# A change to a kernel

A Trainium2 kernel in Tile. Each change is traced through the code before it is run; then its result is given, and at the end why.

## The inputs

From the reference program:

~~~python
D_MODEL = 1024
BATCH = 1
SEQ = 512
DEPTH = 2
HEAD_DIM = 64
A_HEADS = 4
DILATED_PATTERNS = ((128, 1), (512, 4), (2048, 16))
WIN_BLOCK = 64
B_HEADS = 8
MLA_Q_LORA = 384
MLA_KV_LORA = 256
MLA_NOPE = 64
MLA_ROPE = 32
MLA_V = 64
ROPE_THETA = 10000.0
C_HEADS = 4
DIFF_QK = 32
DIFF_V = 64
D_FF = 2816
QUERY_BLOCK = 128
EPS = 1e-6
NEG_INF = -1e30
A_COLS = 3 * A_HEADS * HEAD_DIM
B_COLS = MLA_Q_LORA + MLA_KV_LORA + MLA_ROPE
C_COLS = 2 * (C_HEADS * 2 * DIFF_QK) + C_HEADS * DIFF_V
N_IN = A_COLS + B_COLS + C_COLS
D_MIX = A_HEADS * HEAD_DIM + B_HEADS * MLA_V + C_HEADS * DIFF_V
kernel_name = "hybrid_dilated_mla_diff_macaron_encoder"
_drawn_inputs = setup_inputs
def setup_inputs(seed: int = 0) -> dict:
    key = jax.random.key(seed)
    ks = iter(jax.random.split(key, 32))
    f32 = jnp.float32
    def dense(shape, fan_in):
        return jax.random.normal(next(ks), shape, f32) * (fan_in ** -0.5)
    def gain(shape):
        return 1.0 + 0.02 * jax.random.normal(next(ks), shape, f32)
    return {
        "x": jax.random.normal(next(ks), (BATCH, SEQ, D_MODEL), f32),
        "positions": jnp.broadcast_to(jnp.arange(SEQ, dtype=jnp.int32), (BATCH, SEQ)),
        "ffn1_norm": gain((DEPTH, D_MODEL)),
        "ffn1_w_gate": dense((DEPTH, D_MODEL, D_FF), D_MODEL),
        "ffn1_w_up": dense((DEPTH, D_MODEL, D_FF), D_MODEL),
        "ffn1_w_down": dense((DEPTH, D_FF, D_MODEL), D_FF),
        "mix_norm": gain((DEPTH, D_MODEL)),
        "w_in": dense((DEPTH, D_MODEL, N_IN), D_MODEL),
        "mla_q_norm": gain((DEPTH, MLA_Q_LORA)),
        "mla_w_uq": dense((DEPTH, MLA_Q_LORA, B_HEADS * (MLA_NOPE + MLA_ROPE)), MLA_Q_LORA),
        "mla_kv_norm": gain((DEPTH, MLA_KV_LORA)),
        "mla_w_ukv": dense((DEPTH, MLA_KV_LORA, B_HEADS * (MLA_NOPE + MLA_V)), MLA_KV_LORA),
        "diff_lambda_q1": 0.1 * jax.random.normal(next(ks), (DEPTH, DIFF_QK), f32),
        "diff_lambda_k1": 0.1 * jax.random.normal(next(ks), (DEPTH, DIFF_QK), f32),
        "diff_lambda_q2": 0.1 * jax.random.normal(next(ks), (DEPTH, DIFF_QK), f32),
        "diff_lambda_k2": 0.1 * jax.random.normal(next(ks), (DEPTH, DIFF_QK), f32),
        "diff_head_norm": gain((DEPTH, DIFF_V)),
        "w_out": dense((DEPTH, D_MIX, D_MODEL), D_MIX),
        "ffn2_norm": gain((DEPTH, D_MODEL)),
        "ffn2_w_gate": dense((DEPTH, D_MODEL, D_FF), D_MODEL),
        "ffn2_w_up": dense((DEPTH, D_MODEL, D_FF), D_MODEL),
        "ffn2_w_down": dense((DEPTH, D_FF, D_MODEL), D_FF),
        "final_norm": gain((D_MODEL,)),
    }
def setup_inputs(seed=0):
    import zlib
    import numpy as np
    out = dict(_drawn_inputs(seed))
    spreads = {}
    factors = {'ffn1_norm': 4.17,
     'mix_norm': 2.944,
     'mla_q_norm': 8.0,
     'mla_kv_norm': 8.0,
     'diff_lambda_k2': 4.032,
     'diff_head_norm': 5.375,
     'ffn2_norm': 5.408,
     'final_norm': 2.741}
    for name, (base, spread) in spreads.items():
        noise = np.random.default_rng([zlib.crc32(name.encode()), seed]).standard_normal(out[name].shape)
        drawn = base * np.exp(spread * noise) if base else spread * noise
        out[name] = __import__('jax').numpy.asarray(drawn.astype(out[name].dtype))
    for name, factor in factors.items():
        out[name] = (out[name] * factor).astype(out[name].dtype)
    return out
~~~

## The kernel

This version passes the check below.

~~~python
import math
from contextlib import ExitStack
from functools import partial
import numpy as np
import concourse.bass as bass
import concourse.tile as tile
from concourse import mybir
F32 = mybir.dt.float32
F32R = mybir.dt.float32r
I32 = mybir.dt.int32
AF = mybir.ActivationFunctionType
ALU = mybir.AluOpType
AX = mybir.AxisListType
P = 128
D = 1024
S = 512
DEPTH = 2
DFF = 2816
KD = D // P
QC = S // P
NJ = DFF // P
HJ = NJ // 2
EPS = 1e-6
A_SLOPE = [2.0 ** -(2 * i + 1) for i in range(4)]
C_SLOPE = [2.0 ** -(2 * i + 2) for i in range(4)]
BIG = 3.0e38
G_F1, G_MIX, G_F2, G_FIN, G_Q, G_KV, G_DH = 0, 16, 32, 48, 56, 62, 66
NG = 68
C_ID, C_BONES, C_ONES, C_INV, C_SGN, C_CSC, C_ASC = 0, 128, 256, 384, 385, 386, 388
NCONST = 390
class Kern:
    def __init__(self, ctx, tc, io, out):
        self.tc = tc
        self.nc = tc.nc
        self.io = io
        self.out = out
        pool = lambda name, bufs, **kw: ctx.enter_context(tc.tile_pool(name=name, bufs=bufs, **kw))
        self.keep = pool("keep", 1)
        self.slots = pool("slots", 44)
        self.big = pool("big", 7)
        self.wraw = pool("wraw", 3)
        self.whi = pool("whi", 3)
        self.wlo = pool("wlo", 3)
        self.small = pool("small", 12)
        self.dram = pool("dram", 1, space=bass.MemoryType.DRAM)
        self.psum = pool("psum", 8, space=bass.MemoryType.PSUM)
        self.n = 0
        self.nd, self.ba = [], [[] for _ in range(4)]
    def name(self, s):
        self.n += 1
        return f"{s}_{self.n}"
    def slot(self, s, dt=F32, parts=P):
        return self.slots.tile([parts, S], dt, tag="s", name=self.name(s))
    def pair(self, s):
        return self.slot(s + "h", F32R), self.slot(s + "l", F32R)
    def bigt(self, s, shape, dt=F32):
        return self.big.tile(shape, dt, tag="b", name=self.name(s))
    def ps(self, s):
        return self.psum.tile([P, S], F32, tag="ps", name=self.name(s))
    def col(self, s, n=1):
        return self.small.tile([P, n], F32, tag=f"c{n}", name=self.name(s))
    def stream(self, blocks):
        self.blocks = blocks
        self.loaded = {}
        self.halves = {}
        self.nload = self.nsplit = self.nget = 0
        self.advance()
    def advance(self):
        nc = self.nc
        while self.nload < len(self.blocks) and self.nload < self.nget + 3:
            src = self.blocks[self.nload]
            t = self.wraw.tile(list(src.shape), F32, tag="w", name=self.name("wr"))
            nc.sync.dma_start(t, src)
            self.loaded[self.nload] = t
            self.nload += 1
        while self.nsplit < self.nload and self.nsplit < self.nget + 2:
            t = self.loaded.pop(self.nsplit)
            hi = self.whi.tile(list(t.shape), F32R, tag="w", name=self.name("wh"))
            lo = self.wlo.tile(list(t.shape), F32R, tag="w", name=self.name("wl"))
            nc.scalar.copy(hi, t)
            nc.vector.tensor_tensor(lo, t, hi.bitcast(F32), ALU.subtract)
            self.halves[self.nsplit] = (hi, lo)
            self.nsplit += 1
    def weight(self):
        self.advance()
        w = self.halves.pop(self.nget)
        self.nget += 1
        return w
    def mm3(self, ps, a, b, first, last):
        mm = self.nc.tensor.matmul
        mm(ps, a[0], b[0], start=first, stop=False)
        mm(ps, a[0], b[1], start=False, stop=False)
        mm(ps, a[1], b[0], start=False, stop=last)
    def split(self, src, s, scale=None):
        hi, lo = self.pair(s)
        nc = self.nc
        if scale is None:
            nc.scalar.copy(hi, src)
            nc.vector.tensor_tensor(lo, src, hi.bitcast(F32), ALU.subtract)
        else:
            nc.scalar.activation(hi, src, AF.Copy, scale=scale)
            nc.vector.scalar_tensor_tensor(lo, src, scale, hi.bitcast(F32), ALU.mult, ALU.subtract)
        return hi, lo
    class Norm:
        pass
    def norm_chunk(self, nm, src, gain):
        nc = self.nc
        if gain is not None:
            nm.xg.append(self.split(src, "xg", gain))
        sq = self.slot("sq")
        nc.scalar.activation(sq, src, AF.Square)
        if nm.acc is None:
            nm.acc = sq
        else:
            nc.gpsimd.tensor_tensor(nm.acc, nm.acc, sq, ALU.add)
    def new_norm(self):
        nm = Kern.Norm()
        nm.xg, nm.acc, nm.r = [], None, None
        return nm
    def rstd(self, acc, ones, dim, keep=None):
        nc = self.nc
        s = self.split(acc, "ss")
        ps = self.ps("ssq")
        nc.tensor.matmul(ps, ones, s[0], start=True, stop=False)
        nc.tensor.matmul(ps, ones, s[1], start=False, stop=True)
        v = self.slot("var")
        nc.vector.tensor_scalar(v, ps, 1.0 / dim, EPS, ALU.mult, ALU.add)
        y = self.slot("y")
        nc.scalar.activation(y, v, AF.Ln)
        nc.scalar.activation(y, y, AF.Exp, scale=-0.5)
        t = self.slot("nt")
        nc.vector.tensor_tensor(t, y, y, ALU.mult)
        nc.vector.tensor_tensor(t, t, v, ALU.mult)
        nc.vector.tensor_scalar(t, t, -0.5, 1.5, ALU.mult, ALU.add)
        r = self.slot("r")
        nc.vector.tensor_tensor(r, t, y, ALU.mult)
        return r
    def rcol(self, r):
        nc = self.nc
        ps = self.ps("rc")
        for t in range(QC):
            nc.tensor.transpose(ps[:, t * P:(t + 1) * P], r[:, t * P:(t + 1) * P], self.ident)
        c = self.col("rcol", 4)
        nc.vector.tensor_copy(c, ps.rearrange("p (t c) -> p t c", t=QC)[:, :, 0])
        return c
    def setup(self):
        nc, io, keep = self.nc, self.io, self.keep
        self.x = []
        self.gains = keep.tile([P, NG], F32, name="gains")
        nc.scalar.dma_start(self.gains, io["gains"])
        for k in range(KD):
            t = keep.tile([P, S], F32, name=f"x{k}")
            nc.scalar.dma_start(t, io["xT"][:, k, :])
            self.x.append(t)
        cst = keep.tile([P, NCONST], F32, name="cst")
        nc.scalar.dma_start(cst, io["consts"])
        self.ident = cst[:, C_ID:C_ID + P]
        self.cst = cst
        rep = keep.tile([P, 256], F32R, name="rep")
        nc.vector.tensor_copy(rep, cst[:, C_BONES:C_BONES + 256])
        self.bones = rep[:, 0:P]
        self.ones = rep[:, P:2 * P]
    def setup_angles(self):
        nc, io, keep = self.nc, self.io, self.keep
        cst = self.cst
        self.posr = keep.tile([P, S], I32, name="posr")
        nc.sync.dma_start(self.posr, io["pos"].partition_broadcast(P))
        self.posc = keep.tile([P, QC], I32, name="posc")
        nc.sync.dma_start(self.posc, io["posc"])
        ang = self.slot("ang")
        nc.vector.tensor_copy(ang, self.posr)
        nc.vector.tensor_scalar(ang, ang, cst[:, C_INV:C_INV + 1], None, ALU.mult)
        kk = self.slot("kk")
        magic = 1.5 * 2.0 ** 23
        nc.vector.tensor_scalar(kk, ang, 1.0 / (2 * math.pi), magic, ALU.mult, ALU.add)
        nc.vector.tensor_scalar(kk, kk, magic, None, ALU.subtract)
        c1 = 6.28125
        c2 = float(np.float32(np.floor((2 * math.pi - c1) * 2.0 ** 21) / 2.0 ** 21))
        c3 = 2 * math.pi - c1 - c2
        for c in (c1, c2, c3):
            nc.vector.scalar_tensor_tensor(ang, kk, -c, ang, ALU.mult, ALU.add)
        lim = 3.1415925
        nc.vector.tensor_scalar(ang, ang, lim, -lim, ALU.min, ALU.max)
        self.sinT = keep.tile([P, S], F32, name="sinT")
        self.cosT = keep.tile([P, S], F32, name="cosT")
        nc.scalar.activation(self.sinT, ang, AF.Sin)
        nc.vector.tensor_scalar(self.sinT, self.sinT, cst[:, C_SGN:C_SGN + 1], None, ALU.mult)
        nc.scalar.activation(kk, ang, AF.Sin, scale=0.5)
        nc.vector.tensor_tensor(kk, kk, kk, ALU.mult)
        nc.vector.tensor_scalar(self.cosT, kk, -2.0, 1.0, ALU.mult, ALU.add)
    def setup_bias(self, q):
        nc = self.nc
        d, f, nd = self.slot("di", I32), self.slot("df"), self.slot("nd")
        nc.gpsimd.tensor_tensor(d, self.posr, self.posc[:, q:q + 1].broadcast_to([P, S]), ALU.subtract)
        nc.vector.tensor_copy(f, d)
        nc.vector.scalar_tensor_tensor(nd, f, -1.0, f, ALU.mult, ALU.min)
        t = self.dram.tile([P, S], F32, name=f"nd{q}")
        nc.gpsimd.dma_start(t, nd)
        self.nd.append(t)
        for h in range(4):
            b = self.slot("bi")
            nc.gpsimd.dma_start(b, self.io["lncm"][h, :, q, :])
            nc.gpsimd.tensor_tensor(b, b, nd, ALU.add)
            t = self.dram.tile([P, S], F32, name=f"ba{h}_{q}")
            nc.gpsimd.dma_start(t, b)
            self.ba[h].append(t)
    def ffn_blocks(self, l, f):
        out = []
        for h in range(2):
            for j in range(HJ):
                for g in range(2):
                    out.append(self.io["wgu"][l, f, h * HJ + j, :, g])
            for m in range(KD):
                out.append(self.io["wdn"][l, f, h, m, :, 0:6])
                out.append(self.io["wdn"][l, f, h, m, :, 6:11])
        return out
    def ffn(self, nm, done, tasks=()):
        nc = self.nc
        r = rh = None
        tasks = list(tasks)
        for half in range(2):
            hh = [self.bigt("hh", [P, 4, S], F32R) for _ in range(3)]
            hl = [self.bigt("hl", [P, 4, S], F32R) for _ in range(3)]
            for j in range(HJ):
                pss = []
                for g in range(2):
                    w = self.weight()
                    ps = self.ps("gu")
                    for k in range(KD):
                        self.mm3(ps, (w[0][:, k, :], w[1][:, k, :]), nm.xg[k], k == 0, k == KD - 1)
                    pss.append(ps)
                    if r is None:
                        nc.scalar.preload_act_table_set("natural_log_exp_and_others")
                        r = self.rstd(nm.acc, self.ones, D)
                        rh = self.slot("rh")
                        nc.vector.tensor_scalar(rh, r, 0.5, None, ALU.mult)
                if tasks and j % 2:
                    tasks.pop(0)()
                t1 = self.slot("t1")
                nc.vector.tensor_tensor(t1, pss[0], r, ALU.mult)
                nc.scalar.activation(t1, t1, AF.Silu)
                nc.vector.tensor_tensor(t1, pss[1], t1, ALU.mult)
                a, b = j // 4, j % 4
                nc.scalar.copy(hh[a][:, b, :], t1)
                nc.vector.tensor_tensor(hl[a][:, b, :], t1, hh[a][:, b, :].bitcast(F32), ALU.subtract)
            if half == 1:
                nm.xg = None
            for m in range(KD):
                ps = self.ps("dn")
                for c in range(2):
                    w = self.weight()
                    for i in range(6 - c):
                        k = 6 * c + i
                        a, b = k // 4, k % 4
                        self.mm3(ps, (w[0][:, i, :], w[1][:, i, :]), (hh[a][:, b, :], hl[a][:, b, :]),
                                 k == 0, k == HJ - 1)
                t = self.slot("dt")
                nc.vector.tensor_tensor(t, ps, rh, ALU.mult)
                nc.vector.tensor_tensor(self.x[m], self.x[m], t, ALU.add)
                if half == 1:
                    done(m)
    def scores(self, q, k, rows, qc):
        ps = self.ps("sc")
        c = slice(qc * P, (qc + 1) * P)
        self.mm3(ps, (q[0][rows, c], q[1][rows, c]), (k[0][rows, :], k[1][rows, :]), True, True)
        return ps
    def biased_max(self, ps, bias, scale):
        p, nm = self.slot("p"), self.col("nm")
        self.nc.vector.tensor_tensor_reduce(p, ps, bias, -scale, BIG, ALU.add, ALU.min, accum_out=nm)
        return p, p, nm, -1.0
    def plain_max(self, ps):
        nm = self.col("nm")
        self.nc.vector.tensor_reduce(nm, ps, AX.X, ALU.max, negate=True)
        return None, ps, nm, 1.0
    def exp(self, e):
        p, src, nm, scale = e
        if p is None:
            p = self.slot("p")
        s = self.col("s")
        self.nc.scalar.activation(p, src, AF.Exp, bias=nm, scale=scale, accum_out=s)
        return p, s
    def new_pt(self):
        return (self.bigt("pth", [P, QC, S], F32R), self.bigt("ptl", [P, QC, S], F32R))
    def turn(self, u, pt):
        nc = self.nc
        ps = self.ps("tr")
        for k in range(QC):
            c = slice(k * P, (k + 1) * P)
            nc.tensor.transpose(ps[:, c], u["p"][:, c], self.ident)
        c = slice(u["qc"] * P, (u["qc"] + 1) * P)
        u["t"] = (pt[0][:, :, c], pt[1][:, :, c], ps.rearrange("p (k c) -> p k c", k=QC))
    def turned_hi(self, u):
        hi, lo, src = u["t"]
        self.nc.scalar.copy(hi, src)
    def turned_lo(self, u):
        hi, lo, src = u["t"]
        self.nc.vector.tensor_tensor(lo, src, hi.bitcast(F32), ALU.subtract)
    def weigh(self, v, par, pt, o, odd):
        nc = self.nc
        ps = self.ps("av")
        c = slice(odd * P, (odd + 1) * P)
        for k in range(QC):
            nc.tensor.matmul(ps, v[:, par, k, c], pt[0][:, k, :], start=(k == 0), stop=False)
            nc.tensor.matmul(ps, v[:, par, k, c], pt[1][:, k, :], start=False, stop=(k == QC - 1))
        mine, other = (slice(64, 128), slice(0, 64)) if odd else (slice(0, 64), slice(64, 128))
        nc.scalar.copy(o[mine, :], ps[other, :])
        nc.vector.tensor_tensor(o[mine, :], ps[mine, :], o[mine, :], ALU.add)
    def put_v(self, v, par0, npar, kc, ps, rc):
        nc = self.nc
        src = ps.rearrange("p (a e c) -> p a e c", e=2, c=64)
        dst = v[:, par0:par0 + npar, kc, :].rearrange("p a (f c) -> p a f c", f=4)
        hi = dst[:, :, 0:4:3, :]
        lo = dst[:, :, 1:3, :]
        nc.scalar.activation(hi, src, AF.Copy, scale=rc)
        for e in range(2):
            nc.vector.scalar_tensor_tensor(lo[:, :, e, :], src[:, :, e, :], rc, hi[:, :, e, :].bitcast(F32),
                                           ALU.mult, ALU.subtract)
    def mix_blocks(self, l):
        io = self.io
        out = [io["wf"][l, t] for t in range(4)]
        out += [io["wv"][l, :, 2 * i:2 * i + 2] for i in range(4)]
        out += [io["wf"][l, t] for t in range(4, 13)]
        out += [io["wkpe"][l]]
        out += [io["wkvv"][l]]
        out += [io["wuq"][l, :, 4:6], io["wkvn"][l], io["wuq"][l, :, 0:2], io["wuq"][l, :, 2:4]]
        out += [io["wo"][l, m] for m in range(KD)]
        return out
    def project(self, nm, r, scale=None):
        nc = self.nc
        w = self.weight()
        ps = self.ps("pj")
        for k in range(KD):
            self.mm3(ps, (w[0][:, k, :], w[1][:, k, :]), nm.xg[k], k == 0, k == KD - 1)
        if nm.r is None:
            nm.r = self.rstd(nm.acc, self.ones, D)
            nm.rc = self.rcol(nm.r)
        t = self.slot("pt")
        nc.vector.tensor_tensor(t, ps, nm.r, ALU.mult)
        return t
    def rope(self, t, n, s):
        nc = self.nc
        sh = self.slot("rsh")
        nc.vector.stream_shuffle(sh[0:n], t[0:n], list(range(16, 32)) + list(range(16)))
        o = self.slot(s)
        nc.gpsimd.tensor_tensor(sh[0:n], sh[0:n], self.sinT[0:n], ALU.mult)
        nc.gpsimd.tensor_tensor(t[0:n], t[0:n], self.cosT[0:n], ALU.mult)
        nc.gpsimd.tensor_tensor(o[0:n], t[0:n], sh[0:n], ALU.add)
        hi, lo = self.pair(s)
        nc.scalar.copy(hi[0:n], o[0:n])
        nc.vector.tensor_tensor(lo[0:n], o[0:n], hi[0:n].bitcast(F32), ALU.subtract)
        return hi, lo
    def mix(self, l, nm, done):
        nc, io = self.nc, self.io
        g = self.gains
        lam_init = 0.8 - 0.6 * math.exp(-0.3 * l)
        nc.scalar.preload_act_table_set("natural_log_exp_and_others")
        lv = self.slot("lv")
        nc.scalar.dma_start(lv[:, 0:128], io["lams"][l:l + 1, :].partition_broadcast(P))
        e = self.col("le", 2)
        lam = self.col("lam", 2)
        junk = self.slot("junk")
        for i in range(2):
            nc.vector.tensor_tensor_reduce(junk[:, 0:32], lv[:, 64 * i:64 * i + 32], lv[:, 64 * i + 32:64 * i + 64],
                                           1.0, 0.0, ALU.mult, ALU.add, accum_out=e[:, i:i + 1])
        nc.scalar.activation(e, e, AF.Exp)
        nc.vector.tensor_tensor(lam[:, 0:1], e[:, 1:2], e[:, 0:1], ALU.subtract)
        nc.vector.tensor_scalar(lam[:, 0:1], lam[:, 0:1], lam_init, None, ALU.subtract)
        nc.vector.tensor_scalar(lam[:, 1:2], g[:, G_DH + l:G_DH + l + 1], 1.0 - lam_init, None, ALU.mult)
        nlam, gdh = lam[:, 0:1], lam[:, 1:2]
        aq, ak = [], []
        for t in range(2):
            aq.append(self.split(self.project(nm, None), "aq", self.cst[:, C_ASC + t:C_ASC + t + 1]))
        for t in range(2):
            ak.append(self.split(self.project(nm, None), "ak"))
        va = self.bigt("va", [P, 2, QC, 256], F32R)
        vc = self.bigt("vc", [P, 2, QC, 256], F32R)
        pv = [self.ps("pv") for _ in range(QC)]
        for i in range(4):
            w = self.weight()
            for t in range(QC):
                c = slice(t * P, (t + 1) * P)
                for kk in range(2):
                    k = 2 * i + kk
                    self.mm3(pv[t], (nm.xg[k][0][:, c], nm.xg[k][1][:, c]), (w[0][:, kk, :], w[1][:, kk, :]),
                             k == 0, k == KD - 1)
        for t in range(QC):
            self.put_v(va, 0, 2, t, pv[t][:, 0:256], nm.rc[:, t:t + 1])
            self.put_v(vc, 0, 2, t, pv[t][:, 256:512], nm.rc[:, t:t + 1])
        nq, nkv = self.new_norm(), self.new_norm()
        for t in range(3):
            self.norm_chunk(nq, self.project(nm, None), g[:, G_Q + 3 * l + t:G_Q + 3 * l + t + 1])
        for t in range(2):
            self.norm_chunk(nkv, self.project(nm, None), g[:, G_KV + 2 * l + t:G_KV + 2 * l + t + 1])
        cq, ck = [], []
        for t in range(2):
            cq.append(self.split(self.project(nm, None), "cq", self.cst[:, C_CSC + t:C_CSC + t + 1]))
        for t in range(2):
            ck.append(self.split(self.project(nm, None), "ck"))
        w = self.weight()
        ps = self.ps("kpe")
        for k in range(KD):
            self.mm3(ps[0:32], (w[0][:, k, :], w[1][:, k, :]), nm.xg[k], k == 0, k == KD - 1)
        kt = self.slot("kt")
        nc.vector.tensor_tensor(kt[0:32], ps[0:32], nm.r[0:32], ALU.mult)
        krot = self.rope(kt, 32, "krot")
        nm.xg = nm.r = nm.acc = None
        mixed = {}
        units, prep = [], {}
        outs = {}
        def middle(u):
            rs = []
            for p, s in u["e"]:
                ri = self.col("ri")
                nc.vector.reciprocal(ri, s)
                rs.append(ri)
            p = u["p"] = u["e"][0][0]
            if len(rs) == 2:
                nc.vector.tensor_tensor(rs[1], rs[1], nlam, ALU.mult)
            for (q, s), ri in zip(u["e"], rs):
                nc.gpsimd.tensor_scalar(q, q, ri, 1.0, ALU.mult, ALU.mult)
            if len(rs) == 2:
                nc.gpsimd.tensor_tensor(p, p, u["e"][1][0], ALU.add)
        def head_a(h):
            pr, odd = divmod(h, 2)
            rows = slice(64 * odd, 64 * odd + 64)
            st = {}
            def load(u):
                u["b"] = self.slot("bias")
                nc.sync.dma_start(u["b"], self.ba[h][u["qc"]])
            def front(u):
                u["e"] = [self.biased_max(self.scores(aq[pr], ak[pr], rows, u["qc"]), u["b"], A_SLOPE[h])]
            def post():
                if not odd:
                    outs["a", pr] = self.slot("oa")
                o = outs["a", pr]
                self.weigh(va, pr, st["pt"], o, odd)
                if odd:
                    mixed[pr] = self.split(o, "ma")
            return st, load, front, post
        def head_c(h):
            pr, odd = divmod(h, 2)
            st = {}
            def load(u):
                u["b"] = self.slot("bias")
                nc.sync.dma_start(u["b"], self.nd[u["qc"]])
            def front(u):
                u["e"] = []
                for c in range(2):
                    rows = slice(64 * odd + 32 * c, 64 * odd + 32 * c + 32)
                    u["e"].append(self.biased_max(self.scores(cq[pr], ck[pr], rows, u["qc"]), u["b"], C_SLOPE[h]))
            def post():
                if not odd:
                    outs["c", pr] = self.slot("oc")
                o = outs["c", pr]
                self.weigh(vc, pr, st["pt"], o, odd)
                if odd:
                    sq = self.slot("sq")
                    nc.scalar.activation(sq, o, AF.Square)
                    r = self.rstd(sq, self.bones, 64)
                    nc.vector.scalar_tensor_tensor(o, o, gdh, r, ALU.mult, ALU.mult)
                    mixed[6 + pr] = self.split(o, "mc")
            return st, load, front, post
        bt = {}
        def prep_norm():
            bt["rq"] = self.rstd(nq.acc, self.ones, 384)
            nc.vector.tensor_scalar(bt["rq"], bt["rq"], 96 ** -0.5, None, ALU.mult)
            bt["rkv"] = self.rstd(nkv.acc, self.ones, 256)
            bt["rkc"] = self.rcol(bt["rkv"])
        def prep_v(t):
            if t == 0:
                bt["wv"] = self.weight()
                bt["vb"] = [self.bigt("vb", [P, 2, QC, 256], F32R) for _ in range(2)]
            w = bt["wv"]
            c = slice(t * P, (t + 1) * P)
            ps = self.ps("pv")
            for k in range(2):
                self.mm3(ps, (nkv.xg[k][0][:, c], nkv.xg[k][1][:, c]), (w[0][:, k, :], w[1][:, k, :]), k == 0, k == 1)
            for i in range(2):
                self.put_v(bt["vb"][i], 0, 2, t, ps[:, 256 * i:256 * i + 256], bt["rkc"][:, t:t + 1])
        def prep_rope(t):
            if t == 0:
                bt["wr"] = self.weight()
                bt["qrot"] = []
            w = bt["wr"]
            ps = self.ps("qr")
            for k in range(3):
                self.mm3(ps, (w[0][:, t, k, :], w[1][:, t, k, :]), nq.xg[k], k == 0, k == 2)
            qt = self.slot("qt")
            nc.vector.tensor_tensor(qt, ps, bt["rq"], ALU.mult)
            bt["qrot"].append(self.rope(qt, P, "qrot"))
        def prep_pair(pr):
            if pr == 0:
                bt["wk"] = self.weight()
            if pr % 2 == 0:
                bt["wq"] = self.weight()
            wk, wq, qrot = bt["wk"], bt["wq"], bt["qrot"]
            ps = self.ps("qn")
            for k in range(3):
                self.mm3(ps, (wq[0][:, pr % 2, k, :], wq[1][:, pr % 2, k, :]), nq.xg[k], k == 0, k == 2)
            qe = self.slot("qe")
            nc.vector.tensor_tensor(qe, ps, bt["rq"], ALU.mult)
            qe = self.split(qe, "qe")
            ps = self.ps("kn")
            for k in range(2):
                self.mm3(ps, (wk[0][:, pr, k, :], wk[1][:, pr, k, :]), nkv.xg[k], k == 0, k == 1)
            ke = self.slot("ke")
            nc.vector.tensor_tensor(ke, ps, bt["rkv"], ALU.mult)
            ke = self.split(ke, "ke")
            qo, ko = self.pair("qo"), self.pair("ko")
            for i in range(2):
                b = 64 * (pr % 2)
                for dst, src in ((qo[i][0:64], qe[i][64:128]), (ko[i][0:64], ke[i][64:128]),
                                 (qe[i][64:96], qrot[pr // 2][i][b:b + 32]),
                                 (qo[i][64:96], qrot[pr // 2][i][b + 32:b + 64]),
                                 (ke[i][64:96], krot[i][0:32]), (ko[i][64:96], krot[i][0:32])):
                    nc.sync.dma_start(dst.bitcast(F32), src.bitcast(F32))
            bt["qk", 2 * pr], bt["qk", 2 * pr + 1] = (qe, ke), (qo, ko)
        def head_b(h):
            pr, odd = divmod(h, 2)
            st = {}
            def front(u):
                q, k = bt["qk", h]
                u["e"] = [self.plain_max(self.scores(q, k, slice(0, 96), u["qc"]))]
            def post():
                if not odd:
                    outs["b", pr] = self.slot("ob")
                o = outs["b", pr]
                self.weigh(bt["vb"][pr // 2], pr % 2, st["pt"], o, odd)
                if odd:
                    mixed[2 + pr] = self.split(o, "mb")
            return st, None, front, post
        units = []
        for hd in [head_a(h) for h in range(4)] + [head_c(h) for h in range(4)] + [head_b(h) for h in range(8)]:
            for qc in range(QC):
                units.append({"qc": qc, "head": hd})
        prep = {15: [prep_norm], 22: [partial(prep_rope, 0)], 23: [partial(prep_rope, 1)]}
        for t in range(4):
            prep[17 + t] = [partial(prep_v, t)]
        for pr in range(4):
            prep.setdefault(26 + 8 * pr, []).append(partial(prep_pair, pr))
        n = len(units)
        at = lambda j: units[j] if 0 <= j < n else None
        for i in range(-6, n + 3):
            for f in prep.get(i, ()):
                f()
            u = at(i + 5)
            if u and u["head"][1]:
                u["head"][1](u)
            u = at(i + 1)
            if u:
                middle(u)
            u = at(i + 2)
            if u:
                u["e"] = [self.exp(e) for e in u["e"]]
            u = at(i)
            if u:
                st = u["head"][0]
                if u["qc"] == 0:
                    st["pt"] = self.new_pt()
                self.turn(u, st["pt"])
                self.turned_hi(u)
            u = at(i - 1)
            if u:
                self.turned_lo(u)
            u = at(i + 3)
            if u:
                u["head"][2](u)
            u = at(i - 2)
            if u and u["qc"] == QC - 1:
                u["head"][3]()
        order = [0, 1, 6, 7, 2, 3, 4, 5]
        for m in range(KD):
            w = self.weight()
            ps = self.ps("po")
            for i, k in enumerate(order):
                self.mm3(ps, (w[0][:, k, :], w[1][:, k, :]), mixed[k], i == 0, i == KD - 1)
            nc.vector.tensor_tensor(self.x[m], self.x[m], ps, ALU.add)
            done(m)
    def run(self):
        nc, g = self.nc, self.gains_cols
        blocks = []
        for l in range(DEPTH):
            blocks += self.ffn_blocks(l, 0) + self.mix_blocks(l) + self.ffn_blocks(l, 1)
        self.setup()
        self.stream(blocks)
        nm = self.new_norm()
        for k in range(KD):
            self.norm_chunk(nm, self.x[k], g(G_F1, k))
        def follow(base):
            nxt = self.new_norm()
            return nxt, (lambda m: self.norm_chunk(nxt, self.x[m], None if base is None else g(base, m)))
        for l in range(DEPTH):
            nxt, done = follow(G_MIX + 8 * l)
            tasks = [self.setup_angles] + [partial(self.setup_bias, q) for q in range(QC)] if l == 0 else []
            self.ffn(nm, done, tasks)
            nm = nxt
            nxt, done = follow(G_F2 + 8 * l)
            self.mix(l, nm, done)
            nm = nxt
            nxt, done = follow(G_F1 + 8 * (l + 1) if l + 1 < DEPTH else None)
            self.ffn(nm, done)
            nm = nxt
        r = self.rstd(nm.acc, self.ones, D)
        for k in range(KD):
            o = self.slot("out")
            nc.vector.scalar_tensor_tensor(o, self.x[k], g(G_FIN, k), r, ALU.mult, ALU.mult)
            nc.sync.dma_start(self.out[:, k, :], o)
    def gains_cols(self, base, k):
        return self.gains[:, base + k:base + k + 1]
def emit(tc, io, out):
    with ExitStack() as ctx, tc.manual_schedule():
        Kern(ctx, tc, io, out).run()
def host_layout(inp):
    f = {k: np.asarray(v) for k, v in inp.items()}
    ca = np.ascontiguousarray
    a = {}
    a["xT"] = ca(f["x"][0].T.reshape(KD, P, S).transpose(1, 0, 2))
    pos = f["positions"].astype(np.int32, copy=False)
    a["pos"] = ca(pos.reshape(1, S))
    a["posc"] = ca(pos.reshape(QC, P).T)
    def gu(w):
        return w.reshape(DEPTH, KD, P, NJ, P).transpose(0, 3, 2, 1, 4)
    a["wgu"] = ca(np.stack([np.stack([gu(f[n + "_w_gate"]), gu(f[n + "_w_up"])], axis=3)
                            for n in ("ffn1", "ffn2")], axis=1))
    a["wdn"] = ca(np.stack([f[n + "_w_down"].reshape(DEPTH, 2, HJ, P, KD, P).transpose(0, 1, 4, 3, 2, 5)
                            for n in ("ffn1", "ffn2")], axis=1))
    w = f["w_in"].reshape(DEPTH, KD, P, -1).transpose(0, 2, 1, 3)
    feats = [0, 128, 256, 384] + [768 + P * i for i in range(5)] + [1440 + P * i for i in range(4)]
    a["wf"] = ca(np.stack([w[..., c:c + P] for c in feats], axis=1))
    a["wkpe"] = ca(w[..., 1408:1440])
    a["wv"] = ca(np.concatenate([w[..., 512:768], w[..., 1952:2208]], axis=-1))
    uq = f["mla_w_uq"].reshape(DEPTH, 3, P, 8, 96)
    nope = uq[..., :64].reshape(DEPTH, 3, P, 4, P)
    rope = uq[..., 64:].reshape(DEPTH, 3, P, 2, P)
    a["wuq"] = ca(np.concatenate([nope, rope], axis=3).transpose(0, 2, 3, 1, 4))
    ukv = f["mla_w_ukv"].reshape(DEPTH, 2, P, 8, 128)
    a["wkvn"] = ca(ukv[..., :64].reshape(DEPTH, 2, P, 4, P).transpose(0, 2, 3, 1, 4))
    a["wkvv"] = ca(ukv[..., 64:].reshape(DEPTH, 2, P, 512).transpose(0, 2, 1, 3))
    a["wo"] = ca(f["w_out"].reshape(DEPTH, KD, P, KD, P).transpose(0, 3, 2, 1, 4))
    def cols(v):
        return v.reshape(-1, P).T
    dh = f["diff_head_norm"]
    a["gains"] = ca(np.concatenate([
        cols(f["ffn1_norm"]), cols(f["mix_norm"]), cols(f["ffn2_norm"]), cols(f["final_norm"]),
        cols(f["mla_q_norm"]), cols(f["mla_kv_norm"]), np.concatenate([dh, dh], axis=1).T], axis=1))
    a["lams"] = ca(np.concatenate([f["diff_lambda_q1"], f["diff_lambda_k1"],
                                   f["diff_lambda_q2"], f["diff_lambda_k2"]], axis=1))
    c = np.zeros((P, NCONST), np.float32)
    p = np.arange(P)
    c[:, C_ID:C_ID + P] = np.eye(P)
    c[:, C_BONES:C_BONES + P] = (p[:, None] // 64) == (p[None, :] // 64)
    c[:, C_ONES:C_ONES + P] = 1.0
    inv = np.float32(10000.0) ** (-np.arange(16, dtype=np.float32) / np.float32(16))
    c[:, C_INV] = inv[p % 16]
    c[:, C_SGN] = np.where(p % 32 < 16, -1.0, 1.0)
    for t in range(2):
        c[:, C_CSC + t] = [32 ** -0.5 / C_SLOPE[2 * t + i // 64] for i in range(P)]
        c[:, C_ASC + t] = [0.125 / A_SLOPE[2 * t + i // 64] for i in range(P)]
    a["consts"] = c
    d = np.abs(np.arange(S)[:, None] - np.arange(S)[None, :])
    n = (d <= 64) * 1 + ((d % 4 == 0) & (d <= 256)) * 1 + (d % 16 == 0) * 1
    ln = np.where(n > 0, np.log(np.maximum(n, 1)), -1e30).astype(np.float32)
    ln = ln.reshape(QC, P, S).transpose(1, 0, 2)
    a["lncm"] = np.stack([ln * np.float32(1.0 / s) for s in A_SLOPE])
    return a
def kernel(**inputs):
    import concourse.bacc as _bacc
    from concourse.bass_utils import run_bass_kernel_spmd as _run
    nc = _bacc.Bacc("TRN2", target_bir_lowering=False, num_devices=1)
    arrays, io = {}, {}
    for name, a in host_layout(inputs).items():
        arrays[f"in_{name}_dram"] = a
        io[name] = nc.dram_tensor(f"in_{name}_dram", a.shape, mybir.dt.from_np(a.dtype), kind="ExternalInput").ap()
    out = nc.dram_tensor("out_0_dram", (P, KD, S), F32, kind="ExternalOutput").ap()
    with tile.TileContext(nc) as tc:
        emit(tc, io, out)
    r = _run(nc, [arrays], core_ids=[0])
    y = r.results[0]["out_0_dram"]
    return np.ascontiguousarray(y.transpose(1, 0, 2).reshape(1, D, S).transpose(0, 2, 1))
~~~

## The check

Each version is built for the chip and then run in the instruction-level simulator with its race detector on. The run must end, and the outputs must be finite and agree with the reference within bounds. A version can fail by a data race, a semaphore race, a deadlock, NaN or inf, wrong values, a read of memory that it has not written, or a refusal by the build. The simulator fills memory that was never written with NaN and refuses most reads of bytes that still belong to an earlier tile. Tile gives a tile its slot at its first write; tiles of one tag take their slots in the order in which the code first writes them, while other ready work may be reordered; a deadlock over slots is found when the kernel is built.

## Change 1, to the kernel above

~~~diff
--- before.py
+++ after.py
@@ -1,6 +1,5 @@
 import math
 from contextlib import ExitStack
-from functools import partial
 import numpy as np
 import concourse.bass as bass
 import concourse.tile as tile
@@ -28,6 +27,12 @@
 NG = 68
 C_ID, C_BONES, C_ONES, C_INV, C_SGN, C_CSC, C_ASC = 0, 128, 256, 384, 385, 386, 388
 NCONST = 390
+def finish(steps):
+    while True:
+        try:
+            next(steps)
+        except StopIteration as e:
+            return e.value
 class Kern:
     def __init__(self, ctx, tc, io, out):
         self.tc = tc
@@ -117,17 +122,24 @@
         nm = Kern.Norm()
         nm.xg, nm.acc, nm.r = [], None, None
         return nm
-    def rstd(self, acc, ones, dim, keep=None):
-        nc = self.nc
-        s = self.split(acc, "ss")
+    def rstd_steps(self, acc, ones, dim):
+        nc = self.nc
+        hi, lo = self.pair("ss")
+        nc.scalar.copy(hi, acc)
+        yield
+        nc.vector.tensor_tensor(lo, acc, hi.bitcast(F32), ALU.subtract)
+        yield
         ps = self.ps("ssq")
-        nc.tensor.matmul(ps, ones, s[0], start=True, stop=False)
-        nc.tensor.matmul(ps, ones, s[1], start=False, stop=True)
+        nc.tensor.matmul(ps, ones, hi, start=True, stop=False)
+        nc.tensor.matmul(ps, ones, lo, start=False, stop=True)
+        yield
         v = self.slot("var")
         nc.vector.tensor_scalar(v, ps, 1.0 / dim, EPS, ALU.mult, ALU.add)
+        yield
         y = self.slot("y")
         nc.scalar.activation(y, v, AF.Ln)
         nc.scalar.activation(y, y, AF.Exp, scale=-0.5)
+        yield
         t = self.slot("nt")
         nc.vector.tensor_tensor(t, y, y, ALU.mult)
         nc.vector.tensor_tensor(t, t, v, ALU.mult)
@@ -135,6 +147,14 @@
         r = self.slot("r")
         nc.vector.tensor_tensor(r, t, y, ALU.mult)
         return r
+    def rstd(self, acc, ones, dim):
+        return finish(self.rstd_steps(acc, ones, dim))
+    def split_steps(self, src, s):
+        hi, lo = self.pair(s)
+        self.nc.scalar.copy(hi, src)
+        yield
+        self.nc.vector.tensor_tensor(lo, src, hi.bitcast(F32), ALU.subtract)
+        return hi, lo
     def rcol(self, r):
         nc = self.nc
         ps = self.ps("rc")
@@ -192,18 +212,26 @@
         nc = self.nc
         d, f, nd = self.slot("di", I32), self.slot("df"), self.slot("nd")
         nc.gpsimd.tensor_tensor(d, self.posr, self.posc[:, q:q + 1].broadcast_to([P, S]), ALU.subtract)
+        yield
         nc.vector.tensor_copy(f, d)
         nc.vector.scalar_tensor_tensor(nd, f, -1.0, f, ALU.mult, ALU.min)
+        yield
         t = self.dram.tile([P, S], F32, name=f"nd{q}")
         nc.gpsimd.dma_start(t, nd)
         self.nd.append(t)
         for h in range(4):
             b = self.slot("bi")
             nc.gpsimd.dma_start(b, self.io["lncm"][h, :, q, :])
+            yield
             nc.gpsimd.tensor_tensor(b, b, nd, ALU.add)
             t = self.dram.tile([P, S], F32, name=f"ba{h}_{q}")
             nc.gpsimd.dma_start(t, b)
             self.ba[h].append(t)
+    def setup_all(self):
+        self.setup_angles()
+        for q in range(QC):
+            yield
+            yield from self.setup_bias(q)
     def ffn_blocks(self, l, f):
         out = []
         for h in range(2):
@@ -214,10 +242,9 @@
                 out.append(self.io["wdn"][l, f, h, m, :, 0:6])
                 out.append(self.io["wdn"][l, f, h, m, :, 6:11])
         return out
-    def ffn(self, nm, done, tasks=()):
+    def ffn(self, nm, done, task=None):
         nc = self.nc
         r = rh = None
-        tasks = list(tasks)
         for half in range(2):
             hh = [self.bigt("hh", [P, 4, S], F32R) for _ in range(3)]
             hl = [self.bigt("hl", [P, 4, S], F32R) for _ in range(3)]
@@ -234,8 +261,8 @@
                         r = self.rstd(nm.acc, self.ones, D)
                         rh = self.slot("rh")
                         nc.vector.tensor_scalar(rh, r, 0.5, None, ALU.mult)
-                if tasks and j % 2:
-                    tasks.pop(0)()
+                if task and half + j > 1 and next(task, 1):
+                    task = None
                 t1 = self.slot("t1")
                 nc.vector.tensor_tensor(t1, pss[0], r, ALU.mult)
                 nc.scalar.activation(t1, t1, AF.Silu)
@@ -246,6 +273,8 @@
             if half == 1:
                 nm.xg = None
             for m in range(KD):
+                if task and next(task, 1):
+                    task = None
                 ps = self.ps("dn")
                 for c in range(2):
                     w = self.weight()
@@ -302,16 +331,20 @@
         for k in range(QC):
             nc.tensor.matmul(ps, v[:, par, k, c], pt[0][:, k, :], start=(k == 0), stop=False)
             nc.tensor.matmul(ps, v[:, par, k, c], pt[1][:, k, :], start=False, stop=(k == QC - 1))
+        yield
         mine, other = (slice(64, 128), slice(0, 64)) if odd else (slice(0, 64), slice(64, 128))
         nc.scalar.copy(o[mine, :], ps[other, :])
+        yield
         nc.vector.tensor_tensor(o[mine, :], ps[mine, :], o[mine, :], ALU.add)
-    def put_v(self, v, par0, npar, kc, ps, rc):
+        yield
+    def put_v(self, v, kc, ps, rc):
         nc = self.nc
         src = ps.rearrange("p (a e c) -> p a e c", e=2, c=64)
-        dst = v[:, par0:par0 + npar, kc, :].rearrange("p a (f c) -> p a f c", f=4)
+        dst = v[:, :, kc, :].rearrange("p a (f c) -> p a f c", f=4)
         hi = dst[:, :, 0:4:3, :]
         lo = dst[:, :, 1:3, :]
         nc.scalar.activation(hi, src, AF.Copy, scale=rc)
+        yield
         for e in range(2):
             nc.vector.scalar_tensor_tensor(lo[:, :, e, :], src[:, :, e, :], rc, hi[:, :, e, :].bitcast(F32),
                                            ALU.mult, ALU.subtract)
@@ -337,17 +370,19 @@
         t = self.slot("pt")
         nc.vector.tensor_tensor(t, ps, nm.r, ALU.mult)
         return t
-    def rope(self, t, n, s):
+    def rope_steps(self, t, n, s):
         nc = self.nc
         sh = self.slot("rsh")
         nc.vector.stream_shuffle(sh[0:n], t[0:n], list(range(16, 32)) + list(range(16)))
-        o = self.slot(s)
+        yield
         nc.gpsimd.tensor_tensor(sh[0:n], sh[0:n], self.sinT[0:n], ALU.mult)
         nc.gpsimd.tensor_tensor(t[0:n], t[0:n], self.cosT[0:n], ALU.mult)
-        nc.gpsimd.tensor_tensor(o[0:n], t[0:n], sh[0:n], ALU.add)
+        nc.gpsimd.tensor_tensor(t[0:n], t[0:n], sh[0:n], ALU.add)
+        yield
         hi, lo = self.pair(s)
-        nc.scalar.copy(hi[0:n], o[0:n])
-        nc.vector.tensor_tensor(lo[0:n], o[0:n], hi[0:n].bitcast(F32), ALU.subtract)
+        nc.scalar.copy(hi[0:n], t[0:n])
+        yield
+        nc.vector.tensor_tensor(lo[0:n], t[0:n], hi[0:n].bitcast(F32), ALU.subtract)
         return hi, lo
     def mix(self, l, nm, done):
         nc, io = self.nc, self.io
@@ -384,8 +419,8 @@
                     self.mm3(pv[t], (nm.xg[k][0][:, c], nm.xg[k][1][:, c]), (w[0][:, kk, :], w[1][:, kk, :]),
                              k == 0, k == KD - 1)
         for t in range(QC):
-            self.put_v(va, 0, 2, t, pv[t][:, 0:256], nm.rc[:, t:t + 1])
-            self.put_v(vc, 0, 2, t, pv[t][:, 256:512], nm.rc[:, t:t + 1])
+            finish(self.put_v(va, t, pv[t][:, 0:256], nm.rc[:, t:t + 1]))
+            finish(self.put_v(vc, t, pv[t][:, 256:512], nm.rc[:, t:t + 1]))
         nq, nkv = self.new_norm(), self.new_norm()
         for t in range(3):
             self.norm_chunk(nq, self.project(nm, None), g[:, G_Q + 3 * l + t:G_Q + 3 * l + t + 1])
@@ -402,10 +437,9 @@
             self.mm3(ps[0:32], (w[0][:, k, :], w[1][:, k, :]), nm.xg[k], k == 0, k == KD - 1)
         kt = self.slot("kt")
         nc.vector.tensor_tensor(kt[0:32], ps[0:32], nm.r[0:32], ALU.mult)
-        krot = self.rope(kt, 32, "krot")
+        krot = finish(self.rope_steps(kt, 32, "krot"))
         nm.xg = nm.r = nm.acc = None
         mixed = {}
-        units, prep = [], {}
         outs = {}
         def middle(u):
             rs = []
@@ -433,9 +467,9 @@
                 if not odd:
                     outs["a", pr] = self.slot("oa")
                 o = outs["a", pr]
-                self.weigh(va, pr, st["pt"], o, odd)
+                yield from self.weigh(va, pr, st["pt"], o, odd)
                 if odd:
-                    mixed[pr] = self.split(o, "ma")
+                    mixed[pr] = yield from self.split_steps(o, "ma")
             return st, load, front, post
         def head_c(h):
             pr, odd = divmod(h, 2)
@@ -452,20 +486,24 @@
                 if not odd:
                     outs["c", pr] = self.slot("oc")
                 o = outs["c", pr]
-                self.weigh(vc, pr, st["pt"], o, odd)
+                yield from self.weigh(vc, pr, st["pt"], o, odd)
                 if odd:
                     sq = self.slot("sq")
                     nc.scalar.activation(sq, o, AF.Square)
-                    r = self.rstd(sq, self.bones, 64)
+                    r = yield from self.rstd_steps(sq, self.bones, 64)
                     nc.vector.scalar_tensor_tensor(o, o, gdh, r, ALU.mult, ALU.mult)
-                    mixed[6 + pr] = self.split(o, "mc")
+                    yield
+                    mixed[6 + pr] = yield from self.split_steps(o, "mc")
             return st, load, front, post
         bt = {}
-        def prep_norm():
-            bt["rq"] = self.rstd(nq.acc, self.ones, 384)
-            nc.vector.tensor_scalar(bt["rq"], bt["rq"], 96 ** -0.5, None, ALU.mult)
-            bt["rkv"] = self.rstd(nkv.acc, self.ones, 256)
-            bt["rkc"] = self.rcol(bt["rkv"])
+        def prep_q():
+            r = yield from self.rstd_steps(nq.acc, self.ones, 384)
+            nc.vector.tensor_scalar(r, r, 96 ** -0.5, None, ALU.mult)
+            bt["rq"] = r
+        def prep_kv():
+            r = bt["rkv"] = yield from self.rstd_steps(nkv.acc, self.ones, 256)
+            yield
+            bt["rkc"] = self.rcol(r)
         def prep_v(t):
             if t == 0:
                 bt["wv"] = self.weight()
@@ -475,8 +513,9 @@
             ps = self.ps("pv")
             for k in range(2):
                 self.mm3(ps, (nkv.xg[k][0][:, c], nkv.xg[k][1][:, c]), (w[0][:, k, :], w[1][:, k, :]), k == 0, k == 1)
+            yield
             for i in range(2):
-                self.put_v(bt["vb"][i], 0, 2, t, ps[:, 256 * i:256 * i + 256], bt["rkc"][:, t:t + 1])
+                yield from self.put_v(bt["vb"][i], t, ps[:, 256 * i:256 * i + 256], bt["rkc"][:, t:t + 1])
         def prep_rope(t):
             if t == 0:
                 bt["wr"] = self.weight()
@@ -485,9 +524,10 @@
             ps = self.ps("qr")
             for k in range(3):
                 self.mm3(ps, (w[0][:, t, k, :], w[1][:, t, k, :]), nq.xg[k], k == 0, k == 2)
+            yield
             qt = self.slot("qt")
             nc.vector.tensor_tensor(qt, ps, bt["rq"], ALU.mult)
-            bt["qrot"].append(self.rope(qt, P, "qrot"))
+            bt["qrot"].append((yield from self.rope_steps(qt, P, "qrot")))
         def prep_pair(pr):
             if pr == 0:
                 bt["wk"] = self.weight()
@@ -497,15 +537,17 @@
             ps = self.ps("qn")
             for k in range(3):
                 self.mm3(ps, (wq[0][:, pr % 2, k, :], wq[1][:, pr % 2, k, :]), nq.xg[k], k == 0, k == 2)
+            yield
             qe = self.slot("qe")
             nc.vector.tensor_tensor(qe, ps, bt["rq"], ALU.mult)
-            qe = self.split(qe, "qe")
             ps = self.ps("kn")
             for k in range(2):
                 self.mm3(ps, (wk[0][:, pr, k, :], wk[1][:, pr, k, :]), nkv.xg[k], k == 0, k == 1)
+            yield
             ke = self.slot("ke")
             nc.vector.tensor_tensor(ke, ps, bt["rkv"], ALU.mult)
-            ke = self.split(ke, "ke")
+            qe = yield from self.split_steps(qe, "qe")
+            ke = yield from self.split_steps(ke, "ke")
             qo, ko = self.pair("qo"), self.pair("ko")
             for i in range(2):
                 b = 64 * (pr % 2)
@@ -525,24 +567,23 @@
                 if not odd:
                     outs["b", pr] = self.slot("ob")
                 o = outs["b", pr]
-                self.weigh(bt["vb"][pr // 2], pr % 2, st["pt"], o, odd)
+                yield from self.weigh(bt["vb"][pr // 2], pr % 2, st["pt"], o, odd)
                 if odd:
-                    mixed[2 + pr] = self.split(o, "mb")
+                    mixed[2 + pr] = yield from self.split_steps(o, "mb")
             return st, None, front, post
         units = []
         for hd in [head_a(h) for h in range(4)] + [head_c(h) for h in range(4)] + [head_b(h) for h in range(8)]:
             for qc in range(QC):
                 units.append({"qc": qc, "head": hd})
-        prep = {15: [prep_norm], 22: [partial(prep_rope, 0)], 23: [partial(prep_rope, 1)]}
+        starts = {0: [prep_kv()], 1: [prep_q()], 17: [prep_rope(0)], 19: [prep_rope(1)]}
         for t in range(4):
-            prep[17 + t] = [partial(prep_v, t)]
+            starts.setdefault(16 + 2 * t, []).insert(0, prep_v(t))
         for pr in range(4):
-            prep.setdefault(26 + 8 * pr, []).append(partial(prep_pair, pr))
+            starts.setdefault(24 + 8 * pr, []).append(prep_pair(pr))
+        running = []
         n = len(units)
         at = lambda j: units[j] if 0 <= j < n else None
         for i in range(-6, n + 3):
-            for f in prep.get(i, ()):
-                f()
             u = at(i + 5)
             if u and u["head"][1]:
                 u["head"][1](u)
@@ -567,7 +608,13 @@
                 u["head"][2](u)
             u = at(i - 2)
             if u and u["qc"] == QC - 1:
-                u["head"][3]()
+                running.append(u["head"][3]())
+            running += starts.get(i, ())
+            for g in list(running):
+                if next(g, 1):
+                    running.remove(g)
+        for g in running:
+            finish(g)
         order = [0, 1, 6, 7, 2, 3, 4, 5]
         for m in range(KD):
             w = self.weight()
@@ -591,8 +638,7 @@
             return nxt, (lambda m: self.norm_chunk(nxt, self.x[m], None if base is None else g(base, m)))
         for l in range(DEPTH):
             nxt, done = follow(G_MIX + 8 * l)
-            tasks = [self.setup_angles] + [partial(self.setup_bias, q) for q in range(QC)] if l == 0 else []
-            self.ffn(nm, done, tasks)
+            self.ffn(nm, done, self.setup_all() if l == 0 else None)
             nm = nxt
             nxt, done = follow(G_F2 + 8 * l)
             self.mix(l, nm, done)
~~~

### Trace

1. Inventory, in diff order.
 - The `partial` import goes; `finish` drives a generator and returns its value.
 - `rstd` becomes `rstd_steps` (tag "s" slots, one "ps" bank) plus a wrapper; `split_steps` is new.
 - `setup_bias` becomes a generator inside `setup_all`; `ffn` advances it with `next(task, 1)`.
 - `weigh` and `put_v` become generators; `put_v` drops `par0, npar`.
 - `rope_steps` drops tile `o` and adds in place into `t`.
 - The `post` functions and the preps become generators. `prep_norm` splits into `prep_kv` and `prep_q`, and `starts` holds new indices.
 - The unit loop steps a `running` list; leftovers are drained by `finish`.

2. Python protocol. A bare `yield` gives None, so `next(g, 1)` is false until the end and then 1, which removes the generator. Are any calls left that create a generator without driving it? `put_v` is wrapped in `finish` for `va` and `vc` and reached by `yield from` for `vb`; all three `weigh` calls use `yield from`; the `krot` call uses `finish`. No use of `partial`, `prep` or `self.rope(` remains. `for g in list(running)` overwrites `g = self.gains`, but every read of `g[...]` stands above the loop and no nested function reads `g`; `gdh` and `nlam` are already taken.

3. Does the bias setup finish before `mix` reads `self.ba` and `self.nd`? Each q costs one yield in `setup_all`, two before the DRAM write and four in the head loop: 7. Four q give 28 yields, so call 29 ends it. Calls offered: half 0 has j=2..10, 9, plus 8 for m; half 1 has j=1..10, half+j>1, giving 10, plus 8. The total is 35. Call 27 is half 1's j=10, and call 29 comes at m=1. All twenty DRAM tiles are written before `mix`. `nd` is live across the four heads and `b` across one yield; with 16 `xg` slots plus `r`, `rh` and a few temporaries, 44 is far off.

4. Order of weights. Blocks after `wkpe`: `wkvv`, `wuq 4:6`, `wkvn`, `wuq 0:2`, `wuq 2:4`, `wo`. Takers: `prep_v(0)` at i=16, `prep_rope(0)` at 17, `prep_pair(0)` at 24 (two), `prep_pair(2)` at 40. These match. The `wv` halves are now read until i=22 while `wr` is held from 17 to 19. With `wv`=N, getting N+1 splits N+2, which makes three live tiles in pools of 3. Getting N+2 at 24 splits N+3, after N was last read at 22. At 40, getting N+4 splits N+5 while `wk` (N+2) stays; N+3 was last read at 32, so one slot is free.

5. Producers before consumers. `prep_kv` starts at 0: hi 0, lo 1, matmul 2, var 3, y 4, r 5, `rcol` 6. `prep_q` starts at 1 and sets `rq` at 6. First readers come at 17 (`rkc`) and 18 (`rq`). `prep_rope(0)`: matmul 17, shuffle 18, GpSimd 19, hi 20, lo and append 21; `prep_rope(1)` appends at 23. So `qrot[0]` and `qrot[1]` have the right order. `prep_pair(0)`: matmul 24, qe and kn 25, ke and qe hi 26, qe lo and ke hi 27, ke lo, DMAs and `bt["qk"]` 28. `front` of unit 32 runs at i=29. The others end at 36, 44 and 52, against fronts at 37, 45 and 53. Each is one iteration ahead.

6. `vb` contents: `prep_v(t)` starts at 16+2t and ends at 19+2t, the last at 25. Head 8 has its `weigh` at i=37. Every [t] slice of both tiles is written by then.

7. Does the "b" pool of 7 cycle? At i=17 live: `va`, `vc`, pt pair of head 3, pt pair of head 4, then `vb[0]`: 7. Its first write precedes the last `va` read in program order, but needs no eighth slot. `vb[1]` is first written at 18, after the `weigh` matmuls of head 3 at 17 freed `va` and that pt pair. At 20 head 5's pair makes `vc`, two `vb`, four pt: 7. It fits.

8. Outputs `o`. Even head: matmul at i, ScalarE copy i+1, VectorE add i+2, end i+3. The odd head's matmul is at i+4 and it writes the other 64 partitions. The split follows at i+7 and i+8. Head 15's post begins at 65; the loop ends at 66 and `finish` completes the add and split before `mixed` is read by the `wo` loop.

9. Is there a slot cycle in tag "s" (44)? After projections: aq/ak 8, cq/ck 8, nq 7, nkv 5, krot 2 = 30. Biases 3 and p 3 give 36 near i=3, and the rstd temporaries replace the accumulators; aq/ak pair 0 leaves at i=4. Near i=5: 24 for the base without accumulators, kv v,y,t,r 4, q v,y 2, pipeline 6: 36. At i=21: cq/ck pair 1 4 (pair 0 left at 20), nq, nkv, krot 14, mixed 4, pipeline 8, ropes 4: 34. At i=28: after `front` frees the last cq/ck, nq+nkv+krot+qrot 18, mixed 4, p 5, oc, sq and hi 3, pair tiles 8 with ke: at most 39.

10. Later peaks. i=35: 18, mixed 6, pair 0 tiles 8, p 3, oc 1, qe/ke work 4: 40. i=41: qrot[0] gone after 36, so 16+6+8+3, oc and v,y,t,r 5, ob 1, qe 1: 40. At 51 the `xg` inputs of nq and nkv are gone. All stay under 44.

11. PSUM banks (8). The new holders keep a bank across a few iterations. Around i=20: scores 2, `tr` 2, `pv` 2, `qr` 1, with head 3's `av` drained at 19: 7. In the b phase: scores 2, `tr` 2, `av`, `qn` or `kn`, `ssq`: 7. Each release is by ScalarE or VectorE work emitted before any further demand. The engines' reads of one bank stay ordered by Tile's dependencies; the Trainium skill, in its PSUM page, says two engines on one bank and quadrant at once raise an error, and here each step names the same tile, so the order is tracked.

12. In-place `rope_steps`. `t[0:n]` is both input and output of an elementwise GpSimd add; each element's value is read at its own place. By the GPSIMD page of the Trainium skill core k works on its own 16 partitions, and the two operands share those partitions. The shuffle read the old `t` before, and hi/lo read the sum after. The arithmetic is unchanged. `kt` rows 32 upward are neither written nor read.

13. Weighing. No fault was followed to a failure. The riskiest accesses are the `vb[0]` first write at i=17, closed by the count of 7 in pool "b", and `bt["qk", h]` read at 29, closed by the last assignment in `prep_pair` at 28. A miscounted slot peak remains the residual danger; the forecast is a pass.

Verdict before the run: it passes the check (chance of passing: 87 in 100).

### Result

The version passed the check.

## Why change 1 passed

A near version deadlocked:

~~~text
DeadlockException: Deadlock detected!
Tile wh_770_3985 (needed by I-3987, InstTensorCopy from kernel.py::85) is waiting for a slot of tag 'w' of pool 'whi' (bufs=2); all of that tag's slots are held by wh_557_3352, wh_751_3925.
If the tiles on a line above must be live at the same time, raise bufs= for their tag or give some of them another tag.
  line 721, in kernel: with tile.TileContext(nc) as tc:
~~~

From that version to this one:

~~~diff
--- before.py
+++ after.py
@@ -42,9 +42,9 @@
         pool = lambda name, bufs, **kw: ctx.enter_context(tc.tile_pool(name=name, bufs=bufs, **kw))
         self.keep = pool("keep", 1)
-        self.slots = pool("slots", 48)
+        self.slots = pool("slots", 44)
         self.big = pool("big", 7)
         self.wraw = pool("wraw", 3)
-        self.whi = pool("whi", 2)
-        self.wlo = pool("wlo", 2)
+        self.whi = pool("whi", 3)
+        self.wlo = pool("wlo", 3)
         self.small = pool("small", 12)
         self.dram = pool("dram", 1, space=bass.MemoryType.DRAM)
~~~

The easiest break is the weight split pool. `prep_v(0)` takes `wkvv` at i=16, and `prep_v(3)` still reads it at i=22. `starts` puts `prep_rope(0)` at i=17, where `while self.nsplit < self.nload and self.nsplit < self.nget + 2` already splits the next block, `wkvn`. `wkvv`, `wuq 4:6` and `wkvn` are then live together. `self.whi = pool("whi", 3)` holds exactly three, and `wlo` likewise.

The near version had 2 in each. Its message says `wh_770_3985` waits while `wh_557_3352` and `wh_751_3925` hold both slots. Counting `name()` calls identifies them. After `wh_751`, made in `prep_v(0)`, come its `wl`, two `vb` and one `pv` (755). Iteration 17 then makes one bias, two `ri`, two `s`, one `tr`, six for the scores, one `av` (768), `wr` (769) and `wh_770`.

The wanted copy stands in program order before the reads at i=18 to 22 that would free `wh_557`. Later work likely queues behind it on ScalarE, which closes the cycle. The rule, that a slot is freed only after its tile's last access, here a read, comes from Tile's slot scheme. The near version's 48 "s" slots did not help, since the tag is another one; 44 suffices by this run.

On a chip. No chip run of this version is shown, and a pass in the simulator leaves that open.

The trace in hindsight. The forecast was right. Step 4 decided it: its "three live tiles in pools of 3" is exactly what the near version lacked. It left out that taking `wuq 0:2` at i=24 splits `wuq 2:4`, but that also makes three. Three steps have wrong details, none of which changes the forecast. Step 8's split at i+7 and i+8 holds for the a and b heads; an odd c head first runs `rstd_steps`, so its split comes at i+13 and i+14. Step 9 gives 36 "s" tiles near i=3, but at i=1 both accumulators are still held beside three `ss` tiles, which makes about 39. Step 10 counts 8 pair 0 tiles at i=35, but `front` last read `qe` and `ke` at i=32, so only the four of `qo` and `ko` remain; its 8 at i=41 has the same fault. Recounted and holding: 29 calls needed of 35 offered, 7 "b" tiles at i=17 and i=20, `bt["qk", h]` set at 28 and read at 29, and head 15's leftovers drained by `finish`. Step 13 ranked the `vb[0]` write and the `bt["qk", h]` read as riskiest and passed over the weight pools, which were equally full. The result settles the doubt over the 44-slot peak for the build and simulator.

To carry over. When a consumer of a prefetched weight is spread over more iterations or the next `weight()` call moves inside its span, count the held tiles plus the one that `advance` splits ahead, and compare that with `bufs` of both split pools.
